# A change to a kernel

A Trainium2 kernel in Tile. Each change is traced through the code before it is run; then its result is given, and at the end why.

## The inputs

From the reference program:

~~~python
D_MODEL = 1024
BATCH = 1
SEQ = 2048
DEPTH = 1
HEAD_DIM = 64
N_HEADS_A = 8
N_KV_A = 2
N_HEADS_B = 8
N_KV_B = 2
WIDTH_A = N_HEADS_A * HEAD_DIM
WIDTH_B = N_HEADS_B * HEAD_DIM
MIX_WIDTH = WIDTH_A + WIDTH_B
Q_BLOCK = 128
WINDOW = 128
GRID_W = 64
ROPE_THETA = 10000.0
EPS = 1e-6
D_FF = ((8 * D_MODEL + 3 * 256 - 1) // (3 * 256)) * 256
IN_COLS = (N_HEADS_A + 2 * N_KV_A + N_HEADS_B + 2 * N_KV_B) * HEAD_DIM
SPLITS = tuple(int(s) for s in np.cumsum([WIDTH_A, N_KV_A * HEAD_DIM, N_KV_A * HEAD_DIM,
                                           WIDTH_B, N_KV_B * HEAD_DIM])[:])
kernel_name = "hybrid_axial_global_windowed_sink_gqa_encoder"
_drawn_inputs = setup_inputs
def setup_inputs(seed: int = 0) -> dict:
    key = jax.random.key(seed)
    ks = jax.random.split(key, 16)
    f32 = jnp.float32
    def gain(k, n):
        return 1.0 + 0.05 * jax.random.normal(k, (DEPTH, n), f32)
    def dense(k, fan_in, fan_out):
        return jax.random.normal(k, (DEPTH, fan_in, fan_out), f32) * fan_in ** -0.5
    return {
        "x": jax.random.normal(ks[0], (BATCH, SEQ, D_MODEL), f32),
        "norm_mix_pre": gain(ks[1], D_MODEL),
        "w_in": dense(ks[2], D_MODEL, IN_COLS),
        "q_norm_a": gain(ks[3], HEAD_DIM),
        "k_norm_a": gain(ks[4], HEAD_DIM),
        "sink_b": 0.5 * jax.random.normal(ks[5], (DEPTH, N_HEADS_B), f32),
        "group_norm_a": gain(ks[6], WIDTH_A),
        "group_norm_b": gain(ks[7], WIDTH_B),
        "w_out": dense(ks[8], MIX_WIDTH, D_MODEL),
        "norm_mix_post": gain(ks[9], D_MODEL),
        "norm_ffn_pre": gain(ks[10], D_MODEL),
        "w_gate": dense(ks[11], D_MODEL, D_FF),
        "w_up": dense(ks[12], D_MODEL, D_FF),
        "w_down": dense(ks[13], D_FF, D_MODEL),
        "norm_ffn_post": gain(ks[14], D_MODEL),
    }
def setup_inputs(seed=0):
    import zlib
    import numpy as np
    out = dict(_drawn_inputs(seed))
    spreads = {}
    factors = {'sink_b': 8.0}
    for name, (base, spread) in spreads.items():
        noise = np.random.default_rng([zlib.crc32(name.encode()), seed]).standard_normal(out[name].shape)
        drawn = base * np.exp(spread * noise) if base else spread * noise
        out[name] = __import__('jax').numpy.asarray(drawn.astype(out[name].dtype))
    for name, factor in factors.items():
        out[name] = (out[name] * factor).astype(out[name].dtype)
    return out
~~~

## The kernel

This version passes the check below. Parts that the changes do not touch are left out, as marked.

~~~python
from contextlib import ExitStack
import numpy as np
import concourse.bass as bass
import concourse.tile as tile
from concourse import mybir
from concourse.masks import make_identity
from concourse._compat import with_exitstack
F32 = mybir.dt.float32
F32R = mybir.dt.float32r
AF = mybir.ActivationFunctionType
ALU = mybir.AluOpType
AX = mybir.AxisListType
PSUM = bass.MemoryType.PSUM
DRAM = bass.MemoryType.DRAM
P = 128
S = 2048
D = 1024
NT = S // P
NK = D // P
HD = 64
DFF = 2816
NFF = DFF // P
CH = 512
# ... lines 24 to 28 left out
AHEAD = 3
NPH = 6
NPL = 4
LATE = 3
GAP = 400
GAP2 = 1000
RC = 3
NM = 5
LAG = AHEAD + LATE + RC + NM + 2
POOL_KT = tuple(k for k in range(NT) if k not in (7, 14, 15))
DVE_HI = (2, 6, 10)
PREP_NS = 500
# ... lines 41 to 43 left out
TAILW = 30000
EARLY = 4
EARLY_NS = 2000
KV_NS = 3500
ES_ROW = 96
B0 = 432
# ... lines 50 to 58 stand in the diff
E1 = 12
def f32(ap):
    return ap.bitcast(F32)
def r32(ap):
    return ap.bitcast(F32R)
ROWS = (slice(0, HD), slice(HD, P))
def mix(*streams):
    live = [[0.0, total, gen] for total, gen in streams]
    while live:
        s = min(live, key=lambda e: e[0] / e[1])
        try:
            s[0] += next(s[2])
        except StopIteration:
            live.remove(s)
def chain(*gens):
    for g in gens:
        yield from g
# ... lines 76 to 88 left out
def rearranged(shape, pattern, sizes):
    left, right = (axes_of(s) for s in pattern.split("->"))
# ... lines 91 to 107 left out
        self.shape, self.dtype, self.pool, self.key, self.real, self.name = tuple(shape), dtype, pool, key, real, name
        self.reads, self.writes = [], []
        self.left, self.end, self.slot = 0, 0.0, None
        self.last = {}
class View:
# ... lines 113 to 116 left out
    def __getitem__(self, idx):
        items = idx if isinstance(idx, tuple) else (idx,)
# ... lines 119 to 148 left out
    return View(root, root.shape, root.dtype, tuple((0, n) for n in root.shape), list(range(len(root.shape))), [])
# ... lines 150 to 156 left out
        self.plan, self.name, self.bufs, self.side, self.psum = plan, name, bufs, side, psum
        self.real, self.close_real, self.opened = None, None, None
        self.roots = []
    def tile(self, shape, dtype, tag=None, bufs=None, name=None):
        root = Root(shape, dtype, self, (self, tag), name=name)
        slots = self.plan.slots.setdefault(root.key, [None] * (bufs or self.bufs))
        assert len(slots) == (bufs or self.bufs)
        self.plan.queue.setdefault(root.key, []).append(root)
        self.roots.append(root)
        return view(root)
class Op:
    def __init__(self, n, eng, call, args, kw, cost):
        self.n, self.eng, self.call, self.args, self.kw, self.cost = n, eng, call, args, kw, cost
        self.deps, self.users, self.roots = set(), [], []
        self.ready, self.end = 0.0, None
class Recorder:
    def __init__(self, plan, eng, real):
        self.plan, self.eng, self.real = plan, eng, real
# ... lines 175 to 180 left out
class Plan:
    def __init__(self, layer, look=0.0):
        self.layer, self.nc, self.look = layer, layer.nc, look
        self.ops, self.slots, self.queue = [], {}, {}
# ... lines 185 to 244 left out
    def pool(self, name, bufs, side, psum):
        p = PlannedPool(self, name, bufs, side, psum)
        def opening():
            p.real, p.close_real = self.layer.real_pool(name, bufs, side, psum)
        p.opened = self.event(opening)
        def close():
            users = {o for o in self.ops if any(r.pool is p for r in o.roots)}
            self.event(lambda: p.close_real(), users)
        return p, close
# ... lines 254 to 257 left out
    def order(self):
        left, heads, ready, parked = {}, {k: 0 for k in self.queue}, {e: [] for e in (None, "PE", "ACT", "DVE", "POOL", "SP")}, {}
# ... lines 260 to 266 left out
        avail = {e: 0.0 for e in ready}
# ... lines 268 to 271 left out
        seq = []
        def slot_time(op):
            t = 0.0
            for r in op.roots:
                if r.pool is None:
                    continue
                if r.slot is not None:
                    for e, end in r.last.items():
                        if e != op.eng:
                            t = max(t, end + self.latency(e, op.eng))
                    continue
                q, f = self.queue[r.key], free[r.key]
                while heads[r.key] < len(q) and q[heads[r.key]].slot is not None:
                    heads[r.key] += 1
                if not f or (q[heads[r.key]] is not r and (len(f) == 1 or r.key[1] not in LOOSE)):
# ... lines 287 to 314 stand in the diff
                    f = free[r.key]
# ... lines 316 to 321 stand in the diff
                avail["SP"] = start + 450
                dma = max(dma, start + 1100) + op.cost
                op.end = dma
            else:
                op.end = avail[op.eng] = start + op.cost
            for r in op.roots:
                r.left -= 1
                r.end = max(r.end, op.end)
                if r.pool is not None and r.pool.psum:
# ... lines 331 to 336 stand in the diff
                left[u] -= 1
                if not left[u]:
                    lst = ready[u.eng]
                    j = len(lst)
# ... lines 341 to 346 stand in the diff
        real = lambda a: a.real() if isinstance(a, View) else a
        with self.layer.tc.manual_schedule():
            for op in self.order():
                for r in op.roots:
                    if r.pool is not None and r.real is None:
                        r.real = r.pool.real.tile(list(r.shape), r.dtype, tag=f"{r.key[1]}_{r.slot}", bufs=1, name=r.name)
                if op.eng is None:
# ... lines 354 to 356 left out
class Layer:
    def __init__(self, ctx, tc, ins, out):
        self.tc, self.nc, self.plan = tc, tc.nc, None
# ... lines 360 to 402 left out
        self.plan = self.nc = Plan(self)
    def unplanned(self):
        plan, self.plan, self.nc = self.plan, None, self.tc.nc
        plan.issue()
        for name, v in list(vars(self).items()):
            if isinstance(v, View) and v.root.pool is None:
                setattr(self, name, v.real())
            elif isinstance(v, list) and v and isinstance(v[0], View) and v[0].root.pool is None:
                setattr(self, name, [e.real() for e in v])
            elif isinstance(v, list) and v and isinstance(v[0], list):
                setattr(self, name, [[e.real() for e in w] for w in v])
    def pool(self, name, bufs=1, side="left", psum=False):
        return (self.plan.pool if self.plan else self.real_pool)(name, bufs, side, psum)
    def real_pool(self, name, bufs, side, psum):
        kw = {"space": PSUM} if psum else {}
        c = ExitStack()
        p = c.enter_context(self.tc.tile_pool(name=name, bufs=bufs, side=side, reuse_waits="tile", **kw))
        return p, c.close
    def load(self, dst, src, eng=None):
        (eng or self.nc.sync).dma_start(out=dst, in_=src)
    def bcast_row(self, dst, src):
        self.load(dst, src.partition_broadcast(P))
    def rsqrt(self, out, ssq, n, w):
        nc = self.nc
        ms = self.sm.tile([P, 16], F32, tag="ms", name="ms")
        nc.vector.tensor_scalar(ms[:, :w], ssq, 1.0 / n, EPS, op0=ALU.mult, op1=ALU.add)
        nc.gpsimd.tensor_tensor(out, ms[:, :w], self.mhalf[:, :w], op=ALU.pow)
    def bank(self, pool, tag, bufs=1):
        return pool.tile([P, 512], F32, tag=tag, bufs=bufs, name=tag)
    def mm_bank(self):
# ... lines 433 to 439 stand in the diff
        self.ps_p = ps_p
        self.wp, close_wp = self.pool("wp", 2)
        self.wq, close_wq = self.pool("wq", 1, side="right")
        self.load(self.gpre, self.i["norm_mix_pre"].rearrange("(k p) -> p k", p=P))
# ... lines 444 to 453 left out
        mix((2 * 15552, self.proj((0, 1))), (24000, self.wait(20000, self.prep(2))))
        for t in range(2, NT):
# ... lines 456 to 466 left out
            if not last:
                b += [self.bmax(t - 2)]
                if t >= 3:
                    b += [self.bfin(t - 3)]
            mix((15552, self.proj((t,))), (P1W, chain(*b)))
        close_wq()
        close_pp()
        close_kv = self.open_kv(False)
# ... lines 475 to 556 stand in the diff
    def small_consts(self):
        nc = self.nc
        gains = self.sm.tile([P, 2, HD], F32, tag="gains", bufs=1, name="gains")
        big = self.sm.tile([P, 4], F32, tag="big", bufs=1, name="big")
        for j, nm in enumerate(("q_norm_a", "k_norm_a")):
            self.bcast_row(gains[:, j], self.i[nm])
        nc.vector.tensor_tensor(gains, gains, gains, op=ALU.mult)
        nc.vector.tensor_reduce(big[:, 0:2], gains, axis=AX.X, op=ALU.max)
# ... lines 565 to 602 left out
    def load_w_in(self, k0, k1):
# ... lines 604 to 608 left out
        for k in range(k0, k1):
            for n in range(3):
                raw = self.bp.tile([P, 512], F32, tag=("pf", "ph", "pl")[n], bufs=(2, PB, PB)[n], name="wraw")
# ... lines 612 to 625 left out
    def load_x(self, t):
        if t < NT and t not in self.xts:
            if t == 1:
                x_t = self.wp.tile([P, 2, 640], F32, tag="nat", bufs=1, name="x_t")
                x_t = x_t.rearrange("p a b -> p (a b)")[:, 0:D].rearrange("p (k c) -> p k c", k=NK)
            else:
                x_t = self.wp.tile([P, NK, P], F32, tag="x", bufs=1, name="x_t")
            self.load(x_t, self.i["xt"][t])
            self.xts[t] = x_t
    def prep(self, t):
        nc, wp, sm = self.nc, self.wp, self.sm
        self.load_x(t)
        x_t = self.xts[t]
# ... lines 639 to 641 left out
        for h in range(2):
            xv = x_t[:, 4 * h:4 * h + 4]
            xh = wp.tile([P, 4, P], F32R, tag="xh", bufs=4, name="xh")
            xl = wp.tile([P, 4, P], F32R, tag="xl", bufs=4, name="xl")
# ... lines 646 to 650 left out
        T = nc.vector.tensor_tensor
# ... lines 652 to 681 left out
    def evac(self, t, pq):
# ... lines 683 to 685 left out
        kv = pq[2].rearrange("p (a b) -> p a b", a=2)
# ... lines 687 to 691 left out
        for j, hi, lo in ((0, va[:, :, HD:P], va[:, :, 0:HD]), (1, vb[:, :, 0, 0:HD], vb[:, :, 1, 0:HD])):
            src = kv[:, j, P:2 * P].rearrange("p (g d) -> p g d", g=2)
# ... lines 694 to 701 left out
    def rope(self, t):
        nc, wp, sm = self.nc, self.wp, self.sm
# ... lines 704 to 714 left out
        for grp in (1, 0):
            if grp == 0:
                nc.vector.tensor_tensor(a3, a3, f.unsqueeze(2).broadcast_to([P, 10, HD]), op=ALU.mult)
            src = nat[:, grp, :].rearrange("p (h d) -> p h d", d=HD)
# ... lines 719 to 742 left out
        for j, src in ((1, rb), (0, ra)):
# ... lines 744 to 765 left out
        for src, R in ((rb, RB), (ra, RA)):
# ... lines 767 to 779 left out
    def bmax(self, t):
        nc, bp, sm = self.nc, self.bp, self.sm
        RB = self.RB[t]
        R2 = bp.tile([ES_ROW + 2, 2, 512], F32R, tag="R2B", bufs=1, name="R2B")
        for g in range(2):
            self.load(f32(R2)[0:HD, g, :], f32(RB)[ROWS[g], g, :])
        self.R2B[t] = R2
        lo = 1 if t == 0 else 0
        hi = 2 if t == NT - 1 else 3
        n = (hi - lo) * P
        s0 = (t % 4 + lo) * P
        seg = self.K1B[t // 4]
        mx = sm.tile([P, 8], F32, tag="mx", name="mx")
        for h in range(8):
            g, p = h // 4, h % 4
            sc = self.mm_bank()
            nc.tensor.matmul(sc[:, 0:n], lhsT=RB[:, g, p * P:(p + 1) * P], rhs=seg[:, g, s0:s0 + n],
                             start=True, stop=True)
            nc.vector.tensor_tensor_reduce(out=sc[:, 0:n], in0=sc[:, 0:n], in1=self.band[:, lo * P:hi * P],
                                           op0=ALU.add, op1=ALU.max, scale=1.0, scalar=-3.0e38,
                                           accum_out=mx[:, h:h + 1])
            yield 163
        nc.vector.tensor_tensor(mx, mx, self.sink_b, op=ALU.max)
        yield MX_NS
        tp = self.mm_bank()
        nc.tensor.transpose(out=tp[0:8, 0:P], in_=mx, identity=self.ident)
        mr = bp.tile([8, P], F32R, tag="mr", bufs=1, name="mr")
        nc.scalar.activation(mr, tp[0:8, 0:P], AF.Copy, scale=-1.0)
        es = bp.tile([8, P], F32, tag="es", bufs=1, name="es")
        nc.scalar.activation(es, f32(mr), AF.Exp, bias=self.sink_c)
        eh = bp.tile([8, 2, P], F32R, tag="eh", bufs=1, name="eh")
        nc.scalar.activation(eh[:, 0, :], es, AF.Copy)
        nc.vector.tensor_tensor(eh[:, 1, :], es, f32(eh)[:, 0, :], op=ALU.subtract)
        self.load(f32(R2)[HD:HD + 1].rearrange("o g (p c) -> o (g p) c", p=4), f32(mr))
        for j in range(2):
            self.load(f32(R2)[ES_ROW + j:ES_ROW + j + 1].rearrange("o g (p c) -> o (g p) c", p=4), f32(eh)[:, j, :])
        yield 109
    def battn(self, t):
# ... lines 818 to 825 left out
        for u in range(len(units) + BLAG):
# ... lines 827 to 844 left out
            if u >= BLAG:
# ... lines 846 to 850 left out
                V = self.VB[kb % self.NR]
# ... lines 852 to 861 left out
    def brec(self, t):
        oT, cmp, rb = self.bend[t]
        self.recip(cmp, self.RDB[t])
        self.spread(rb, self.RDB[t])
        yield 100
    def bfin(self, t):
        oT, cmp, rb = self.bend.pop(t)
        self.nc.vector.tensor_tensor(oT, oT, rb, op=ALU.mult)
        self.load(self.OB[t], oT)
        yield 100
    def open_kv(self, general):
        self.shifted = general
        self.ps_a, self.close_pa = self.pool("ps_a", psum=True, side="right")
        self.stream = self.attn()
        self.unit = 0
        self.kv, close_kv = self.pool("kv", 2, side="right")
# ... lines 878 to 880 left out
        self.V = ap.tile([P, NT, 2, 192], F32R, tag="V", bufs=1, name="V")
# ... lines 882 to 885 left out
        return close_kv
    def load_kv(self, q):
        if q in self.kv_done:
            return
        self.kv_done.add(q)
        ts = slice(4 * q, 4 * q + 4)
        self.load(f32(self.K1)[:, ts], self.K1D[q].rearrange("t p g c -> p t g c"))
# ... lines 893 to 899 stand in the diff
                self.load(f32(RA[g]), self.QA[t][:, g, :])
            mx = sm.tile([P, 8, 4], F32, tag="mx4", name="mx4")
            for h in range(8):
                g, p = h // 4, h % 4
                for q in range(4):
                    sc = self.mm_bank()
                    nc.tensor.matmul(sc.rearrange("p (t c) -> p t c", t=4), lhsT=RA[g][:, p * P:(p + 1) * P],
                                     rhs=self.K1[:, 4 * q:4 * q + 4, g, :], start=True, stop=True)
                    nc.vector.tensor_reduce(mx[:, h, q:q + 1], sc, axis=AX.X, op=ALU.max)
            m1 = sm.tile([P, 8], F32, tag="mx", name="m1")
# ... lines 910 to 921 stand in the diff
            return
# ... lines 923 to 932 stand in the diff
        self.ns += 1
        if t == 0:
            return self.bank(self.ps_a, "ow") if self.ns % 2 == 0 else self.mm_bank()
        return self.bank(self.ps_a, "a1") if self.ns % 4 == 0 else self.mm_bank()
    def xy_banks(self, t):
        if t == 0:
            return [self.bank(self.ps_a, "a1"), self.bank(self.ps_a, "a2")]
        r = []
        for _ in range(2):
# ... lines 942 to 944 left out
    def take(self, stop):
        while self.unit < stop:
            try:
                c = next(self.stream)
            except StopIteration:
                return
            yield c
# ... lines 952 to 958 left out
    def spread(self, rb, scratch):
        for g in range(2):
            src = scratch[8 * g:8 * g + 8].rearrange("(o c) x -> o (c x)", o=1)
# ... lines 962 to 966 left out
    def attn(self):
        nc = self.nc
        units = [(t, g, kt) for t in range(NT) for g in range(2) for kt in range(NT)]
        pend, acc, XY, out, later, norm = {}, {}, {}, {}, {}, {}
        for u in range(len(units) + AHEAD + LATE + 6):
            self.unit = u
            if u < len(units):
                t, g, kt = units[u]
# ... lines 975 to 983 stand in the diff
                nc.tensor.matmul(sc, lhsT=self.K2[ROWS[g], kt, :], rhs=R1[ROWS[g], g, :], start=False,
                                 stop=not self.shifted)
                if self.shifted:
                    nc.tensor.matmul(sc, lhsT=self.ones_row, rhs=self.sh_row[t][:, g, :], start=False, stop=True)
                nc.scalar.activation(sc, sc, AF.Exp, scale=self.up_s if self.shifted else 1.0)
                ph = self.kv.tile([P, 512], F32R, tag="pha", bufs=NPH, name="pha")
                pl = self.kv.tile([P, 512], F32R, tag="pla", bufs=NPL, name="pla")
                if kt in DVE_HI:
# ... lines 992 to 1006 left out
            if 0 <= u - AHEAD < len(units):
                t, g, kt = units[u - AHEAD]
                ph, pl = pend.pop(u - AHEAD)
                f, l = kt == 0, kt == NT - 1
                if f:
                    XY[t, g] = self.xy_banks(t)
                X, Y = XY[t, g]
                nc.tensor.matmul(X, lhsT=self.V[:, kt, g, 0:P], rhs=ph, start=f, stop=l)
                nc.tensor.matmul(Y, lhsT=self.V[:, kt, g, HD:192], rhs=pl, start=f, stop=False)
                if kt not in POOL_KT:
# ... lines 1017 to 1024 stand in the diff
                    nc.vector.tensor_tensor(oa[ROWS[g]], X[0:HD], oa[ROWS[g]], op=ALU.add)
                    later[u + LATE] = t, g
                yield 432
            if u in later:
                t, g = later.pop(u)
# ... lines 1030 to 1037 stand in the diff
                nc.tensor.matmul(Y, lhsT=self.z1, rhs=al, start=False, stop=True)
                if t < NT - 1:
                    self.den_row(den, Y, cmp, g)
                else:
                    nc.scalar.activation(den[ROWS[g]], Y[HD:P], AF.Copy)
                nc.vector.tensor_tensor(oa[ROWS[g]], Y[0:HD], oa[ROWS[g]], op=ALU.add)
                if g == 1:
                    norm[u + (RC if t < NT - 1 else 1)] = t, 0
                yield 432
            if u in norm:
                t, j = norm.pop(u)
                oa, den, cmp = out[t]
                if t == NT - 1:
                    self.normalize(oa, den, j)
                    done = j == 3
                    norm[u + 1] = t, j + 1
                elif j == 0:
                    self.recip(cmp, self.RDA[t])
                    self.spread(den, self.RDA[t])
                    done = False
                    norm[u + NM] = t, 1
                else:
                    nc.vector.tensor_tensor(oa, oa, den, op=ALU.mult)
                    done = True
                if done:
                    norm.pop(u + 1, None)
                    self.fin[t] = oa
    def load_w_out(self):
        nc, op = self.nc, self.op
# ... lines 1067 to 1073 stand in the diff
            nc.scalar.activation(self.wo_hi[:, j], raw, AF.Copy, scale=self.gg[:, j:j + 1])
            nc.vector.scalar_tensor_tensor(self.wo_lo[:, j], raw, self.gg[:, j:j + 1], f32(self.wo_hi[:, j]),
                                           op0=ALU.mult, op1=ALU.subtract)
    def outproj(self, t):
        nc, op, sm = self.nc, self.op, self.sm
        ob = op.tile([P, 512], F32, tag="ob", bufs=1, name="ob")
        self.load(ob, self.OB[t])
        gs = self.bank(self.ps_a, "ow")
# ... lines 1082 to 1100 left out
        mix_ = op.tile([P, D], F32, tag="mix", bufs=1, name="mix")
        for n in range(2):
            cs = slice(n * 512, (n + 1) * 512)
            for j in range(2):
                h_, l_ = hl[j]
                ps = self.bank(self.ps_a, "ow")
                for p in range(4):
# ... lines 1108 to 1112 left out
                    yield 216
                    nc.tensor.matmul(ps, lhsT=l_[:, pc], rhs=self.wo_hi[:, k, cs], start=False, stop=(p == 3))
                    yield 216
                yield GAP2
                if j == 0:
                    nc.scalar.activation(mix_[:, cs], ps, AF.Copy, scale=rg[:, 0:1])
                else:
                    nc.vector.scalar_tensor_tensor(mix_[:, cs], ps, rg[:, 2:3], mix_[:, cs],
# ... lines 1121 to 1129 stand in the diff
        m_t = tile()
        self.load(m_t, self.MX[t])
        x_t = tile()
        self.load(x_t, self.i["x"][t * P:(t + 1) * P, :])
        xt = tile()
        s2 = sm.tile([P, 2], F32, tag="s2", name="s2")
        r2 = sm.tile([P, 2], F32, tag="r2", name="r2")
# ... lines 1137 to 1141 left out
        nc.vector.tensor_tensor(x_t, x_t, m_t, op=ALU.add)
        self.load(self.X2[t], x_t)
        yield PREP_NS
        nc.scalar.activation(xt, x_t, AF.Square, accum_out=s2[:, 1:2])
# ... lines 1146 to 1165 left out
        T = nc.gpsimd.tensor_tensor
        T(ov[:, 0], xv[:, 0], ov[:, 0], op=ALU.subtract)
        T(xv[:, 0], xv[:, 1], xv[:, 0], op=ALU.subtract)
        yield PREP_NS
        T(xv[:, 1], xv[:, 1], ov[:, 0], op=ALU.subtract)
        T(ov[:, 1], xv[:, 1], ov[:, 1], op=ALU.subtract)
        self.load(self.XB[c][q][:, 1:3], xv)
        self.load(self.XB[c][q][:, 3:5], ov)
        yield PREP_NS
# ... lines 1175 to 1183 stand in the diff
            for q in range(2):
                self.load(st[:, q], (self.XA, self.XB)[b][c][2 * h + q][:, s])
            cs = slice(2 * h * P, (2 * h + 2) * P)
            hi = xh[:, :, cs].rearrange("p k (q c) -> p q k c", q=2)
            lo = xl[:, :, cs].rearrange("p k (q c) -> p q k c", q=2)
            for q in range(2):
                nc.scalar.activation(hi[:, q], st[:, q], AF.Copy)
# ... lines 1191 to 1262 stand in the diff
            self.load(self.AC[c][j][:, p - 1], src)
    def gu_bank(self):
        self.ngu += 1
        return self.bank(self.ps_g, "gu", 5) if self.ngu % 8 < 5 else self.bank(self.ps_h, "gv", 3)
    NJ = NFF // 2
    B_SRC = {1: (0, 0), 2: (1, 0), 3: (1, 1)}
    def wd_quarter(self, j, r, n):
        st = self.fd.tile([P, CH], F32, tag="wdr", bufs=4, name="wdr")
        f = 2 * j + r
        self.load(st, self.i["w_down"][f * P:(f + 1) * P, n * CH:(n + 1) * CH])
        return st
    def wd_combo(self, p, j):
        nc, fd = self.nc, self.fd
# ... lines 1276 to 1282 stand in the diff
            nc.gpsimd.tensor_tensor(src, self.wd_quarter(j, 1, 1), src, op=ALU.subtract)
        elif p == 4:
            src = self.T[j]
            nc.gpsimd.tensor_tensor(src, src, self.wd_quarter(j, 1, 0), op=ALU.subtract)
# ... lines 1287 to 1294 stand in the diff
    def a_combo(self, p, c, j):
        nc, fd = self.nc, self.fd
        st = fd.tile([P, CH], F32, tag="ar", bufs=3, name="ar")
        self.load(st, self.AC[c][j][:, p - 1])
        ah = fd.tile([P, CH], F32R, tag="ah", bufs=4, name="ah")
        al = fd.tile([P, CH], F32R, tag="al", bufs=4, name="al")
        nc.scalar.activation(ah, st, AF.Copy)
        nc.vector.tensor_tensor(al, st, f32(ah), op=ALU.subtract)
        return ah, al
    def down_product(self, p, c, W, last=False):
# ... lines 1305 to 1308 left out
        for j1 in ends:
            ops = []
            for j in range(j0, j1):
                if (p, j) not in W:
                    W[p, j] = self.wd_combo(p, j)
                ops.append((j, *self.a_combo(p, c, j), *W[p, j]))
            for i in range(4):
                ts = slice(i * P, (i + 1) * P)
                for j, ah, al, wh, wl in ops:
                    nc.tensor.matmul(acc[i], lhsT=ah[:, ts], rhs=wh, start=(j == 0), stop=False)
                    nc.tensor.matmul(acc[i], lhsT=ah[:, ts], rhs=wl, start=False, stop=False)
                    nc.tensor.matmul(acc[i], lhsT=al[:, ts], rhs=wh, start=False, stop=(j == self.NJ - 1))
            j0 = j1
# ... lines 1322 to 1329 stand in the diff
                acc = self.down_product(p, c, W)
                p1, p5, u2, u4 = C[c]
                for i in range(4):
                    a = acc[i]
                    if p == 1:
                        nc.scalar.activation(p1[:, i], a, AF.Copy)
                    elif p == 5:
# ... lines 1337 to 1345 left out
            W = {}
        for c in range(2):
            p1, c22, c21, u4 = C[c]
# ... lines 1349 to 1351 left out
            for i in range(4):
                self.finish(8 * c + 4 + i, c21[:, i], c22[:, i])
        W = {}
        for c in range(2):
            p1, c22, c21, u4 = C[c]
            acc = self.down_product(2, c, W, last=(c == 1))
            for i in range(4):
                V(p1[:, i], acc[i], p1[:, i], op=ALU.add)
# ... lines 1360 to 1366 stand in the diff
        r = sm.tile([P, 1], F32, tag="fr", name="fr")
        for n, y in enumerate((y0, y1)):
            junk = fd.tile([P, CH], F32, tag="junk", bufs=1, name="junkf")
            nc.scalar.activation(junk, y, AF.Square, accum_out=sq[:, n:n + 1])
        nc.vector.tensor_tensor(s1, sq[:, 0:1], sq[:, 1:2], op=ALU.add)
        self.rsqrt(r, s1, D, 1)
        for n, y in enumerate((y0, y1)):
# ... lines 1374 to 1415 left out
~~~

## The check

Each version is built for the chip and then run in the instruction-level simulator with its race detector on. The run must end, and the outputs must be finite and agree with the reference within bounds. A version can fail by a data race, a semaphore race, a deadlock, NaN or inf, wrong values, a read of memory that it has not written, or a refusal by the build. The simulator fills memory that was never written with NaN and refuses most reads of bytes that still belong to an earlier tile. Tile gives a tile its slot at its first write; tiles of one tag take their slots in the order in which the code first writes them, while other ready work may be reordered; a deadlock over slots is found when the kernel is built.

## Change 1, to the kernel above

~~~diff
--- before.py
+++ after.py
@@ -50,9 +50,12 @@
 BLAG = 2
 PB = 2
 GU_ORDER = (1, 6, 2, 7, 5, 4, 3)
-FX_P = (1, 6)
-W_BUFS = 5
-WD_BUFS = 18
+FX_P = ((1, 6), (4, 3))
+N_EARLY = 3
+START = ((0, 1), (0, 6), (1, 1)) + tuple((0, p) for p in GU_ORDER[2:]) + tuple((1, p) for p in GU_ORDER[1:])
+W_BUFS = 4
+WD_L = 13
+WD_R = 3
 TAIL = 3
 XR = 3
 E0 = 3
@@ -287,28 +290,35 @@
                     return None
                 t = max(t, min(f)[0])
             return t
-        total = len(self.ops)
-        while len(seq) < total:
-            best = None
-            for e, lst in ready.items():
-                pick, first = None, None
-                n = 0
-                for op in lst:
-                    s = slot_time(op)
-                    if s is None:
-                        continue
-                    s = max(avail[e] if e else 0.0, op.ready, s)
-                    if first is None or s < first:
-                        first = s
-                    n += 1
-                    if pick is None or s + 1e-9 < pick[0] and pick[0] > avail[e] + self.look:
-                        pick = (s, op)
-                    if n >= 40:
-                        break
-                if pick and (best is None or pick[0] < best[0]):
-                    best = pick
-            assert best, "no instruction can go"
-            start, op = best
+        picks, stale, short = {}, set(ready), {e: set() for e in ready}
+        def when(op):
+            s = slot_time(op)
+            return None if s is None else max(avail[op.eng] if op.eng else 0.0, op.ready, s)
+        def choose(e):
+            pick, n = None, 0
+            short[e] = set()
+            for op in ready[e]:
+                s = when(op)
+                if s is None:
+                    short[e].update(r.key for r in op.roots if r.pool is not None and r.slot is None)
+                    continue
+                n += 1
+                if pick is None or s + 1e-9 < pick[0] and pick[0] > avail[e] + self.look:
+                    pick = (s, op)
+                if n >= 40 or pick[0] <= avail[e] + self.look:
+                    break
+            return pick
+        while len(seq) < len(self.ops):
+            for e in stale:
+                picks[e] = choose(e)
+            stale = set()
+            live = [p for p in picks.values() if p]
+            assert live, "no instruction can go"
+            start, op = min(live, key=lambda p: p[0])
+            if when(op) != start:
+                stale.add(op.eng)
+                continue
+            stale.add(op.eng)
             ready[op.eng].remove(op)
             for r in op.roots:
                 if r.pool is not None and r.slot is None:
@@ -316,6 +326,7 @@
                     pick = min(f)
                     f.remove(pick)
                     r.slot = pick[1]
+                    stale.update(e for e in ready if r.key in short[e])
             if op.eng is None:
                 op.end = start
             elif op.eng == "SP":
@@ -331,6 +342,7 @@
                     r.last[op.eng] = op.end
                 if not r.left and r.pool is not None:
                     free[r.key].append((r.end + 300, r.slot))
+                    stale.update(e for e in ready if r.key in short[e])
             seq.append(op)
             for u in op.users:
                 u.ready = max(u.ready, op.end + self.latency(op.eng, u.eng))
@@ -341,6 +353,7 @@
                     while j and lst[j - 1].n > u.n:
                         j -= 1
                     lst.insert(j, u)
+                    stale.add(u.eng)
         self.makespan = max(avail.values())
         return seq
     def issue(self):
@@ -433,7 +446,7 @@
         return self.bank(self.ps, "mm", 3)
     def run(self):
         self.planned()
-        self.sm, close_sm = self.pool("smp", 3)
+        self.sm, close_sm = self.pool("small", 3)
         self.ps, close_ps = self.pool("ps", psum=True)
         self.bp, close_b = self.pool("bp", 2)
         ps_p, close_pp = self.pool("ps_p", psum=True, side="right")
@@ -475,82 +488,95 @@
         self.load_kv(0)
         mix((9000, chain(self.battn(NT - 4), self.heads(NT - 1), self.brec(NT - 4))),
             (9000, self.wait(EARLY_NS, self.take(EARLY))))
-        self.load_kv(NT // 4 - 1)
         close_wp()
-        self.ap, close_a = self.pool("ap", 2, side="right")
-        tail = chain(*(g for t in range(NT - 3, NT) for g in (self.bmax(t), self.bfin(t - 1), self.battn(t), self.brec(t))),
-                     self.bfin(NT - 1))
-        mix((TAILW, tail), (36000, self.take(32 + LAG)))
+        tail = chain(self.stage_tail_b())
+        mix((TAILW, tail), (36000, self.take(16 + AHEAD)))
         close_b()
-        self.rest(close_a, close_kv, close_ps, close_sm)
+        close_out = self.open_out()
+        for _ in self.take(32 + LAG):
+            pass
+        self.rest(close_kv, close_ps, close_out, close_sm)
         reg = self.tc.nc.values_load(self.flag[0:1, 0:1], min_val=0, max_val=1)
         with self.tc.If(reg > 0):
             self.general()
+    def stage_tail_b(self):
+        for t in range(NT - 3, NT):
+            yield from self.bmax(t)
+            yield from self.bfin(t - 1)
+            yield from self.battn(t)
+            yield from self.brec(t)
+        yield from self.bfin(NT - 1)
     def general(self):
         self.sm, close_sm = self.pool("small", 3)
         self.ps, close_ps = self.pool("ps", psum=True)
+        close_out = self.open_out()
         close_kv = self.open_kv(True)
         for q in range(NT // 4):
             self.load_kv(q)
-        self.ap, close_a = self.pool("ap", 2, side="right")
         self.shifts()
         for _ in self.take(32 + LAG):
             pass
-        self.rest(close_a, close_kv, close_ps, close_sm)
-    def rest(self, close_a, close_kv, close_ps, close_sm):
+        self.rest(close_kv, close_ps, close_out, close_sm)
+    def open_out(self):
+        self.fst, close_fst = self.pool("fst")
         self.op, close_op = self.pool("op", 2)
         self.load_w_out()
-        self.ffn_consts(self.op)
+        self.gpost = self.fst.tile([P, D], F32, tag="gp", bufs=1, name="gpost")
+        self.bcast_row(self.gpost, self.i["norm_mix_post"])
+        return close_fst, close_op
+    def rest(self, close_kv, close_ps, close_out, close_sm):
+        close_fst, close_op = close_out
         early = {E0 + (i * E1) // 8: i for i in range(8)}
         for t in range(1, NT):
             side = [self.outproj(t - 1)]
             if t in early:
-                side.append(self.ffn_prep(early[t], lambda: self.op.tile([P, D], F32, tag="xr", bufs=XR, name="xr"),
-                                          lambda: self.bank(self.ps_a, "ow")))
+                side.append(self.ffn_prep(early[t], self.st, lambda: self.bank(self.ps_a, "ow")))
             mix((33000, self.take(32 * t + 32 + LAG)), (11300 + 9 * GAP + 4 * GAP2 + 8 * PREP_NS * (len(side) - 1), chain(*side)))
         for _ in self.take(1 << 30):
             pass
-        close_a()
         close_kv()
         close_ps()
-        for _ in self.outproj(NT - 1):
-            pass
-        close_op()
-        self.close_pa()
-        close_sm()
-        if self.plan:
-            self.unplanned()
-        self.sm, close_sm = self.pool("small", 3)
         self.wg = self.i["w_gate"].rearrange("(k p) n -> p k n", p=P)
         self.wu = self.i["w_up"].rearrange("(k p) n -> p k n", p=P)
         self.fx, close_fx = self.pool("fx", side="right")
         self.ps_g, close_g = self.pool("ps_g", psum=True)
-        self.ngu = 0
+        self.ngu, self.fl = 0, None
+        for _ in self.outproj(NT - 1):
+            pass
+        NJ = NFF // 2
+        X0 = {}
+        start = self.gate_up(0, 0, X0, START)
+        for _ in range(4 * N_EARLY):
+            next(start)
+        close_op()
+        self.close_pa()
         self.fl, close_fl = self.pool("fl")
         self.ps_h, close_h = self.pool("ps_h", psum=True, side="right")
-        self.ffn_consts(self.fl)
-        NJ = NFF // 2
-        for c in range(2):
-            X = {}
-            def sweep(c=c, X=X):
-                for j in range(NJ):
-                    yield from self.gate_up(c, j, X, j == 0)
-            if c == 0:
-                prep = chain(*(self.ffn_prep(t, self.st, self.gu_bank) for t in range(8, NT)))
-                mix((NJ * 56 * 648, sweep()), (8 * 9 * PREP_NS, self.wait(3000, prep)))
-            else:
-                for _ in sweep():
-                    pass
+        def sweep0():
+            yield from start
+            for j in range(1, NJ):
+                yield from self.gate_up(0, j, X0)
+        prep = chain(*(self.ffn_prep(t, self.st, self.gu_bank) for t in range(8, NT)))
+        mix((NJ * 56 * 648, sweep0()), (8 * 9 * PREP_NS, self.wait(3000, prep)))
+        X = {}
+        for j in range(NJ):
+            for _ in self.gate_up(1, j, X):
+                pass
         close_fl()
-        close_fx()
-        self.fd, close_fd = self.pool("fd", side="right")
-        self.gfp = self.fd.tile([P, D], F32, tag="gfp", bufs=1, name="gfp")
+        self.fd, close_fd = self.pool("fd")
+        self.fr, close_fr = None, None
+        self.close_fx = close_fx
+        self.gfp = self.fst.tile([P, D], F32, tag="gp", bufs=1, name="gfp")
         self.bcast_row(self.gfp, self.i["norm_ffn_post"])
         self.down()
+        self.close_fr()
         close_fd()
         close_h()
         close_g()
+        close_fst()
         close_sm()
+        if self.plan:
+            self.unplanned()
     def wait(self, ns, gen):
         yield ns
         yield from gen
@@ -893,7 +919,7 @@
         self.load(f32(self.K2)[:, ts], self.K2D[q].rearrange("t p c -> p t c"))
         self.load(f32(self.V)[:, ts], self.VD[q].rearrange("t p g c -> p t g c"))
     def shifts(self):
-        nc, ap, sm = self.nc, self.ap, self.sm
+        nc, sm = self.nc, self.sm
         for t in range(NT):
             RA = [self.kv.tile([P, 512], F32R, tag="pha", bufs=NPH, name="RAs") for g in range(2)]
             for g in range(2):
@@ -910,12 +936,11 @@
             nc.vector.tensor_reduce(m1, mx, axis=AX.X, op=ALU.max)
             tp = self.mm_bank()
             nc.tensor.transpose(out=tp[0:8, 0:P], in_=m1, identity=self.ident)
-            mr = self.ap.tile([8, P], F32R, tag="mrs", bufs=1, name="mrs")
+            mr = self.kv.tile([8, P], F32R, tag="mrs", bufs=1, name="mrs")
             nc.scalar.activation(mr, tp[0:8, 0:P], AF.Copy, scale=-1.0)
             self.load(self.SH[t], f32(mr))
         self.sh_row = {}
-        self.load_shift(0)
-        self.ones_row = ap.tile([1, P], F32R, tag="ones_row", bufs=1, name="ones_row")
+        self.ones_row = self.kv.tile([1, P], F32R, tag="ones_row", bufs=1, name="ones_row")
         nc.vector.memset(f32(self.ones_row), 1.0)
     def load_q(self, t):
         if t >= NT or t in self.qt:
@@ -923,10 +948,8 @@
         R1 = self.kv.tile([P, 2, 512], F32R, tag="R1", name="R1")
         self.load(f32(R1), self.QA[t])
         self.qt[t] = R1
-        if t > 0 and self.shifted:
-            self.load_shift(t)
     def load_shift(self, t):
-        self.sh_row[t] = self.ap.tile([1, 2, 512], F32R, tag="shr", name="shr")
+        self.sh_row[t] = self.kv.tile([1, 2, 512], F32R, tag="shr", bufs=1, name="shr")
         self.load(f32(self.sh_row[t]).rearrange("o g (p c) -> o (g p) c", p=4),
                   self.SH[t].rearrange("(o h) c -> o h c", o=1))
     def s_bank(self, t):
@@ -975,9 +998,11 @@
                 if g == 0 and kt == 8:
                     self.qt.pop(t - 1, None)
                     self.load_q(t + 1)
-                if t == g == 0 and kt % 4 == 0 and kt < 8:
+                if t == g == 0 and kt in (0, 4, 8):
                     self.load_kv(kt // 4)
                     self.load_kv(kt // 4 + 1)
+                if self.shifted and g == kt == 0:
+                    self.load_shift(t)
                 R1 = self.qt[t]
                 sc = self.s_bank(t)
                 nc.tensor.matmul(sc, lhsT=self.K1[:, kt, g, :], rhs=R1[:, g, :], start=True, stop=False)
@@ -1017,8 +1042,10 @@
                     nc.tensor.matmul(Y, lhsT=self.z1, rhs=ph, start=False, stop=False)
                 if l:
                     if g == 0:
-                        out[t] = (self.ap.tile([P, 512], F32, tag="oa", bufs=2, name="oa"),
-                                  self.ap.tile([P, 512], F32, tag="dena", bufs=1, name="dena"),
+                        first = t == 0 and not self.shifted
+                        pool = self.kv if first else self.op
+                        out[t] = (pool.tile([P, 512], F32, tag="oa", bufs=1 if first else 2, name="oa"),
+                                  pool.tile([P, 512], F32, tag="dena", bufs=1, name="dena"),
                                   self.sm.tile([16, HD], F32, tag="cmp", bufs=2, name="cmpa"))
                     oa = out[t][0]
                     nc.scalar.activation(oa[ROWS[g]], X[HD:P], AF.Copy)
@@ -1030,8 +1057,8 @@
                 oa, den, cmp = out[t]
                 X, Y = XY.pop((t, g))
                 a = acc.pop((t, g))
-                ah = self.ap.tile([P, 512], F32R, tag="aha", bufs=1, name="aha")
-                al = self.ap.tile([P, 512], F32R, tag="ala", bufs=1, name="ala")
+                ah = self.kv.tile([P, 512], F32R, tag="aha", bufs=1, name="aha")
+                al = self.kv.tile([P, 512], F32R, tag="ala", bufs=1, name="ala")
                 nc.scalar.activation(ah, a, AF.Copy)
                 nc.vector.tensor_tensor(al, a, f32(ah), op=ALU.subtract)
                 nc.tensor.matmul(Y, lhsT=self.z1, rhs=ah, start=False, stop=False)
@@ -1067,7 +1094,7 @@
         self.wo_hi = op.tile([P, 8, D], F32R, tag="wo_hi", bufs=1, name="wo_hi")
         self.wo_lo = op.tile([P, 8, D], F32R, tag="wo_lo", bufs=1, name="wo_lo")
         for j in range(8):
-            raw = op.tile([P, D], F32, tag="xr", bufs=XR, name="woraw")
+            raw = self.st()
             for h in range(2):
                 r0 = 512 * (j // 4) + 256 * h + HD * (j % 4)
                 self.load(raw[ROWS[h]], self.i["w_out"][r0:r0 + HD])
@@ -1121,9 +1148,6 @@
                                                    op0=ALU.mult, op1=ALU.add)
                 yield GAP
         self.load(self.MX[t], mix_)
-    def ffn_consts(self, pool):
-        self.gpost = pool.tile([P, D], F32, tag="gpost", bufs=1, name="gpost")
-        self.bcast_row(self.gpost, self.i["norm_mix_post"])
     def ffn_prep(self, t, tile, bank):
         nc, sm = self.nc, self.sm
         c, q, late = t // 8, t % 4, t % 8 >= 4
@@ -1175,9 +1199,9 @@
     X_SRC = {1: (0, 0), 2: (0, 1), 3: (1, 0), 7: (1, 1), 6: (1, 2), 5: (1, 3), 4: (1, 4)}
     def x_combo(self, c, p):
         nc = self.nc
-        pool = self.fx if p in FX_P else self.fl
-        xh = pool.tile([P, 4, CH], F32R, tag=f"xh{p}", bufs=1, name=f"xh{p}")
-        xl = pool.tile([P, 4, CH], F32R, tag=f"xl{p}", bufs=1, name=f"xl{p}")
+        pool, n = (self.fx, 2) if p in FX_P[c] else (self.fl, 5)
+        xh = pool.tile([P, 4, CH], F32R, tag="xh", bufs=n, name="xh")
+        xl = pool.tile([P, 4, CH], F32R, tag="xl", bufs=n, name="xl")
         b, s = self.X_SRC[p]
         for h in range(2):
             st = self.st().rearrange("p (q k c) -> p q k c", q=2, k=4)
@@ -1191,72 +1215,79 @@
                 nc.vector.tensor_tensor(lo[:, q], st[:, q], f32(hi[:, q]), op=ALU.subtract)
         return xh, xl
     def st(self):
-        return self.fl.tile([P, D], F32, tag="st", bufs=4, name="st")
+        return self.fst.tile([P, D], F32, tag="st", bufs=4, name="st")
     def w_load(self, w, j):
-        nc, fx = self.nc, self.fx
-        raw = fx.tile([P, NK, 2 * P], F32, tag="wraw", bufs=2, name="wraw")
+        raw = self.fx.tile([P, NK, 2 * P], F32, tag="wraw", bufs=2, name="wraw")
         self.load(raw, w[:, :, 2 * P * j:2 * P * (j + 1)])
         A = {(r, s): raw[:, 4 * s:4 * s + 4, r * P:(r + 1) * P] for r in (0, 1) for s in (0, 1)}
-        S = {i: fx.tile([P, 4, P], F32, tag=f"s{i}", bufs=1, name=f"s{i}") for i in range(1, 5)}
-        self.sums(nc.gpsimd, S, A[0, 0], A[0, 1], A[1, 0], A[1, 1])
-        return {1: A[0, 0], 2: A[0, 1], 3: S[4], 4: A[1, 1], 5: S[1], 6: S[2], 7: S[3]}
+        return A, {1: A[0, 0], 2: A[0, 1], 4: A[1, 1]}
+    def w_combo(self, A, ops, p):
+        if p not in ops:
+            S = {i: self.fx.tile([P, 4, P], F32, tag=f"s{i}", bufs=1, name=f"s{i}") for i in range(1, 5)}
+            self.sums(self.nc.gpsimd, S, A[0, 0], A[0, 1], A[1, 0], A[1, 1])
+            ops.update({3: S[4], 5: S[1], 6: S[2], 7: S[3]})
+        return ops[p]
     def sums(self, eng, S, a11, a12, a21, a22):
         eng.tensor_tensor(S[1], a21, a22, op=ALU.add)
         eng.tensor_tensor(S[2], S[1], a11, op=ALU.subtract)
         eng.tensor_tensor(S[3], a11, a21, op=ALU.subtract)
         eng.tensor_tensor(S[4], a12, S[2], op=ALU.subtract)
-    def gate_up(self, c, j, X, fresh):
+    def gate_up(self, c, j, X, order=tuple((u, p) for u in (0, 1) for p in GU_ORDER)):
         nc, fx = self.nc, self.fx
-        gate = {}
-        for u, w in enumerate((self.wg, self.wu)):
-            ops = self.w_load(w, j)
-            o = {}
-            def sb(name, bufs):
-                return fx.tile([P, CH], F32, tag=f"{name}{u}", bufs=bufs, name=name)
-            def done(key, src):
+        gate, half = {}, {}
+        for u, p in order:
+            if u not in half:
+                half[u] = {}, *self.w_load((self.wg, self.wu)[u], j)
+            o, A, ops = half[u]
+            def sb(name):
+                return fx.tile([P, CH], F32, tag=f"{name}{u}", bufs=2 - u, name=name)
+            def done(key):
+                src = o[key]
                 if u == 0:
-                    nc.scalar.activation(o[key], src, AF.Silu)
-                    gate[key] = o[key]
+                    nc.scalar.activation(src, src, AF.Silu)
+                    gate[key] = src
                 else:
                     eng = nc.vector if key in ("11", "12") else nc.gpsimd
                     eng.tensor_tensor(gate[key], gate[key], src, op=ALU.mult)
-            for p in GU_ORDER:
-                if fresh and u == 0:
-                    X[p] = self.x_combo(c, p)
-                xh, xl = X[p]
-                wh = fx.tile([P, 4, P], F32R, tag="wh", bufs=W_BUFS, name="wh")
-                wl = fx.tile([P, 4, P], F32R, tag="wl", bufs=W_BUFS, name="wl")
-                nc.scalar.activation(wh, ops[p], AF.Copy)
-                nc.vector.tensor_tensor(wl, ops[p], f32(wh), op=ALU.subtract)
-                ps = self.gu_bank()
-                for k in range(4):
-                    nc.tensor.matmul(ps, lhsT=wh[:, k, :], rhs=xh[:, k, :], start=(k == 0), stop=False)
-                    nc.tensor.matmul(ps, lhsT=wh[:, k, :], rhs=xl[:, k, :], start=False, stop=False)
-                    nc.tensor.matmul(ps, lhsT=wl[:, k, :], rhs=xh[:, k, :], start=False, stop=(k == 3))
-                    yield 648
-                if p == 1:
-                    o["11"] = sb("c11", 2 - u)
-                    nc.scalar.activation(o["11"], ps, AF.Copy)
-                elif p == 6:
-                    o["12"] = sb("c12", 2 - u)
-                    nc.vector.tensor_tensor(o["12"], ps, o["11"], op=ALU.add)
-                elif p == 7:
-                    o["21"] = sb("c21", 2 - u)
-                    nc.vector.tensor_tensor(o["21"], ps, o["12"], op=ALU.add)
-                elif p == 5:
-                    o["22"] = sb("c22", 2 - u)
-                    nc.vector.tensor_tensor(o["22"], ps, o["21"], op=ALU.add)
-                    nc.vector.tensor_tensor(o["12"], ps, o["12"], op=ALU.add)
-                    done("22", o["22"])
-                elif p == 4:
-                    nc.vector.tensor_tensor(o["21"], o["21"], ps, op=ALU.subtract)
-                    done("21", o["21"])
-                elif p == 3:
-                    nc.vector.tensor_tensor(o["12"], ps, o["12"], op=ALU.add)
-                    done("12", o["12"])
-                elif p == 2:
-                    nc.vector.tensor_tensor(o["11"], ps, o["11"], op=ALU.add)
-                    done("11", o["11"])
+            if p not in X:
+                X[p] = self.x_combo(c, p)
+            xh, xl = X[p]
+            w = self.w_combo(A, ops, p)
+            wh = fx.tile([P, 4, P], F32R, tag="wh", bufs=W_BUFS, name="wh")
+            wl = fx.tile([P, 4, P], F32R, tag="wl", bufs=W_BUFS, name="wl")
+            nc.scalar.activation(wh, w, AF.Copy)
+            nc.vector.tensor_tensor(wl, w, f32(wh), op=ALU.subtract)
+            ps = self.gu_bank()
+            for k in range(4):
+                nc.tensor.matmul(ps, lhsT=wh[:, k, :], rhs=xh[:, k, :], start=(k == 0), stop=False)
+                nc.tensor.matmul(ps, lhsT=wh[:, k, :], rhs=xl[:, k, :], start=False, stop=False)
+                nc.tensor.matmul(ps, lhsT=wl[:, k, :], rhs=xh[:, k, :], start=False, stop=(k == 3))
+                yield 648
+            V = nc.vector.tensor_tensor
+            if p == 1:
+                o["11"] = sb("c11")
+                nc.scalar.activation(o["11"], ps, AF.Copy)
+            elif p == 6:
+                o["12"] = sb("c12")
+                V(o["12"], ps, o["11"], op=ALU.add)
+            elif p == 7:
+                o["21"] = sb("c21")
+                V(o["21"], ps, o["12"], op=ALU.add)
+            elif p == 5:
+                o["22"] = sb("c22")
+                V(o["22"], ps, o["21"], op=ALU.add)
+                V(o["12"], ps, o["12"], op=ALU.add)
+                done("22")
+            elif p == 4:
+                V(o["21"], o["21"], ps, op=ALU.subtract)
+                done("21")
+            elif p == 3:
+                V(o["12"], ps, o["12"], op=ALU.add)
+                done("12")
+            elif p == 2:
+                V(o["11"], ps, o["11"], op=ALU.add)
+                done("11")
+        o = half[1][0]
         S = dict(zip((1, 2, 3, 4), (o["11"], o["12"], o["21"], o["22"])))
         self.sums(nc.gpsimd, S, gate["11"], gate["21"], gate["12"], gate["22"])
         for p, src in ((1, gate["11"]), (2, gate["21"]), (3, S[4]), (4, gate["22"]), (5, S[1]), (6, S[2]), (7, S[3])):
@@ -1276,7 +1307,7 @@
         if p in self.B_SRC:
             src = self.wd_quarter(j, *self.B_SRC[p])
         elif p == 5:
-            src = self.T[j] = fd.tile([P, CH], F32, tag=f"T{j}", bufs=1, name=f"T{j}")
+            src = self.T[j] = self.fr.tile([P, CH], F32, tag=f"T{j}", bufs=1, name=f"T{j}")
             nc.gpsimd.tensor_tensor(src, self.wd_quarter(j, 0, 1), self.wd_quarter(j, 0, 0), op=ALU.subtract)
         elif p == 6:
             src = self.T[j]
@@ -1287,8 +1318,10 @@
         else:
             src, b = self.wd_quarter(j, 1, 1), self.wd_quarter(j, 0, 1)
             nc.gpsimd.tensor_tensor(src, src, b, op=ALU.subtract)
-        wh = fd.tile([P, CH], F32R, tag="wdh", bufs=WD_BUFS, name="wdh")
-        wl = fd.tile([P, CH], F32R, tag="wdl", bufs=WD_BUFS, name="wdl")
+        pool, n = (fd, WD_L) if self.nwd % (WD_L + WD_R) < WD_L else (self.fr, WD_R)
+        self.nwd += 1
+        wh = pool.tile([P, CH], F32R, tag="wdh", bufs=n, name="wdh")
+        wl = pool.tile([P, CH], F32R, tag="wdl", bufs=n, name="wdl")
         nc.scalar.activation(wh, src, AF.Copy)
         nc.vector.tensor_tensor(wl, src, f32(wh), op=ALU.subtract)
         return wh, wl
@@ -1322,8 +1355,10 @@
         return acc
     def down(self):
         nc, fd = self.nc, self.fd
-        self.T, W = {}, {}
-        C = [[fd.tile([P, 4, CH], F32, tag=f"C{c}{i}", bufs=1, name=f"C{c}{i}") for i in range(4)] for c in range(2)]
+        self.T, W, self.nwd = {}, {}, 0
+        self.close_fx()
+        self.fr, self.close_fr = self.pool("fr", side="right")
+        C = [[self.fr.tile([P, 4, CH], F32, tag=f"C{c}{i}", bufs=1, name=f"C{c}{i}") for i in range(4)] for c in range(2)]
         V = nc.vector.tensor_tensor
         for p in (1, 5, 6, 7, 4):
             for c in range(2):
@@ -1360,7 +1395,7 @@
                 self.finish(8 * c + i, p1[:, i], u4[:, i])
     def finish(self, t, y0, y1):
         nc, fd, sm = self.nc, self.fd, self.sm
-        x_t = fd.tile([P, D], F32, tag="x2", bufs=2, name="x2f")
+        x_t = self.st()
         self.load(x_t, self.X2[t])
         sq = sm.tile([P, 2], F32, tag="fsq", name="fsq")
         s1 = sm.tile([P, 1], F32, tag="fs1", name="fs1")
~~~

### Trace

1. Hunks in order. Constants: `FX_P` becomes per-c, `START`, `N_EARLY = 3`, `W_BUFS` 5→4, `WD_L/WD_R` 13+3 replace 18. `order()`: cached picks with a `stale` set. `run`/`rest`/`general`: pool `smp`→`small`, `ap` dissolved into `kv` and `op`, new `fst` (tags `st`, `gp`), the FFN goes into the plan, and three FFN units precede the close of `op` and `ps_a`. `shifts`/`load_shift`: tags `mrs`, `ones_row`, `shr` move to `kv`, with `shr` at one buffer. `attn`: K/V loads at kt 0, 4, 8; `oa`/`dena` of t=0 in `kv`. `load_w_out`, `ffn_prep`, `finish`: tiles from `self.st()`. `x_combo`: shared tags `xh`/`xl`, 2 in `fx`, 5 in `fl`. `gate_up`: one loop over (u, p). `down`: `fd` left, `fr` right.

2. Can the cached planner lose an instruction? A blocked op puts its keys into `short[e]`. Assigning a slot and freeing a slot both run `stale.update(e for e in ready if r.key in short[e])`, and a newly ready op runs `stale.add(u.eng)`. A cached pick that changed is caught by `if when(op) != start`, which recomputes it. The early break at `pick[0] <= avail[e] + self.look` ends the scan where the old replacement condition was already false. The head of a queue moves only on a slot assignment, which is covered.

3. Pool nesting. Left SBUF: small, bp, wp; wp and bp close; then fst, op; op closes; fl opens and closes; fd opens and closes; then fst, small. Right: kv closes, fx opens, fx closes in `down`, fr opens and closes. Each side is last in, first out. PSUM left: ps closes, ps_g opens; right: ps_a closes, then ps_h opens.

4. K/V loads. `kt in (0, 4, 8)` loads q = 0,1, then 1,2, then 2,3; `kv_done` drops repeats. Quarter 3 is first needed at kt=12, so it is recorded in time although `self.load_kv(NT // 4 - 1)` is removed.

5. Attention outputs. `take(16 + AHEAD)` stops at unit 19. At u=18, u−AHEAD=15, so `out[0]` is made while `self.op` does not exist yet. `pool = self.kv if first else self.op` evaluates to kv, since t=0 and not shifted. For t=1 the end of g=0 is u=50, after `open_out`. In `general`, `first` is false, and `open_out` runs before `open_kv`. Slot counts are constant per pool: kv 1, op 2.

6. The shift row. `load_shift(t)` runs at g=kt=0, before the `ones_row` matmul of that unit. The last reader of row t−1 is unit (t−1,1,15), recorded earlier, so one buffer suffices. `SH` is written by `shifts()`, which runs before the first `take` in `general`.

7. First FFN units. `START` gives (0,1), (0,6), (1,1), (0,2) and so on. Each unit yields four times, so `4 * N_EARLY` = 12 nexts stop at the last yield of unit 3. These need X[1] and X[6] only, both in `fx` by `FX_P[0]`; `self.fl` is still None but is untouched. `half[u] = {}, *self.w_load(...)` unpacks as o, A, ops. Raw weights take two `wraw` slots. S1..S4 of u=0 are made at (0,6); those of u=1 at (1,6), after all u=0 readers are recorded. Gate values exist before every u=1 `done`, because START keeps all remaining u=0 units ahead of (1,6).

8. PSUM during that stretch. `ngu` is 1, 2, 3, so three `gu` tiles arise beside the still open ps_a. In the plan, tiles become real one slot at a time: `tag=f"{r.key[1]}_{r.slot}", bufs=1`. Unit 4's matmul reads X[2] in `fl`, recorded as opening after `close_pa()`. With mm taking 3 of 8 banks earlier, at most 5 are left for ps_a.

9. Is the same true in `general`? There the real pool gets `tag="gu", bufs=5` while ps_a is open. Printed ps_a tags are `ow`, `a1`, `a2`; the tags of `xy_banks` for t>0 stand in left-out lines. If ps_a holds 3, then 5+3=8 fits; if 5, a pool that reserves all five `gu` slots at once would not fit. The printed lines do not settle this; it remains the main doubt, of kind H.

10. X tiles for c=1. `fl` gets p = 1, 6, 2, 7, 5 and `fx` gets 4, 3. That is 5 and 2 slots, each freed when the c=0 product that held it has its last reader in j=10. No product of c=0 waits for a c=1 tile.

11. `st` queue. `ffn_prep` holds three, leaving one for `x_combo`, whose tile dies after its conversions. `x_combo(1, p)` is recorded after all preparations, and reads `XA`/`XB` rows written by them. `XA[0]` and `XB[0]` rows come from early preparations at t = 3,4,6,7,9,10,12,13, all inside the loop. `gp`: gfp takes the slot after the last reader of gpost. No cycle shows.

12. Down weights. Each p makes 11 pairs, rotating over 16: eleven consecutive indices use at most 11 of fd's 13 and at most 3 of fr's 3. All 11 stay live over both c and still fit, and the next p's pairs wait only for earlier products.

13. Space in `down`, KiB per partition: fd is wdh/wdl 52, wdr 8, ar 6, ah 8, al 8, junk 2 = 84; fr is C 64, T 22, wdh/wdl 12 = 98; fst 20. The sum is 202. The former fd was 72+22+64+8+6+16+2+8+4 = 202, so these are level; the whole-run `small` pool is now beside it, with lines left out, so its bytes cannot be totalled. FFN gate phase: fl 80 + fx 96 + fst 20 = 196 against 200 before. General attention: old ap 19 plus xr/gpost 16 = 35; new kv share 9, op 6, fst 20 = 35.

14. Operands. GpSimd works on SBUF tiles only (`sums`, gate products); PSUM is read by the Vector and Scalar engines, each with one PSUM input. The Trainium skill's PSUM page bars GpSimd from PSUM, and none of the moved lines breaks it. Multiplicands and signs in `gate_up` are unchanged by p.

15. Weighing. Orders, lifetimes and arithmetic hold on the printed lines. The riskiest new access is the write of three `gu` banks while ps_a is open; in the plan and in the `general` copy alike it stays open on hidden tags. Forecast: the version should pass, with a refusal for space the chief alternative.

Verdict before the run: it passes the check (chance of passing: 62 in 100).

### Result

The version passed the check.

## Why change 1 passed

A near version read memory that it had not written, or went out of bounds:

~~~text
RuntimeError: Attempt to read data for sbuf tensor K1_4850 (id: 706) accessed memory that's potentially conflicting with
  - w_hi_328 (line 365, id: 42)
~~~

From that version to this one:

~~~diff
--- before.py
+++ after.py
@@ -999,5 +999,5 @@
                     self.qt.pop(t - 1, None)
                     self.load_q(t + 1)
-                if t == g == 0 and kt % 4 == 0 and kt < 8:
+                if t == g == 0 and kt in (0, 4, 8):
                     self.load_kv(kt // 4)
                     self.load_kv(kt // 4 + 1)
~~~

The place where the near version broke is the fourth K/V quarter. The change removes `self.load_kv(NT // 4 - 1)` from `run`, which had loaded quarter 3 after the early units of `self.take(EARLY)` and ahead of the rest of attention. The passing version replaces it with `if t == g == 0 and kt in (0, 4, 8):`. Its three trips ask for quarters 0 and 1, 1 and 2, 2 and 3, and `kv_done` drops repeats. Quarter 3 is thus recorded at kt=8, before `lhsT=self.K1[:, kt, g, :]` reads it at kt=12.

The near version kept `kt % 4 == 0 and kt < 8`, true only at kt=0 and 4, so it loaded quarters 0, 1 and 2. No printed line of its planned path loaded quarter 3. Its message shows a read of `K1_4850` meeting bytes of `w_hi_328`. The read is likely the matmul of t=0, g=0, kt=12; the message does not name the instruction. `general` loads all four quarters itself in `for q in range(NT // 4)`.

The deciding rule, most reads of bytes still belonging to an earlier tile are refused, comes from the statement of the check and from the message. That kt=12 needs quarter 3 comes from the code: `ts = slice(4 * q, 4 * q + 4)`.

On a chip. No chip run of this version is shown, and a pass in the simulator leaves that open.

The trace in hindsight. The forecast was right. Step 4 decided it: it recounted the three trips and tied them to the removed load, which is exactly where the near version failed. Step 15 nevertheless ranked the three `gu` banks as the riskiest access and gave step 4 no weight. Steps 9 and 13 rested on left-out lines: the remaining `ps_a` tags, and the bytes of the whole-run `small` pool. The pass settles both for this build: the `general` copy was not refused for PSUM, and SBUF had room. Whether the simulator executed `general` depends on the flag, which no printed run shows. The recounted totals of step 13, 202 against 202, 196 against 200 and 35 against 35, hold.

To carry over. When an early load of one part of a tile is removed, run the remaining load condition over all its trips and check that every part is written before its first reader.
